# A change to a kernel

A Trainium2 kernel in raw Bass. Each change is traced through the code before it is run; then its result is given, and at the end why.

## The inputs

From the reference program:

~~~python
D_MODEL = 1024
BATCH = 1
SEQ = 256
DEPTH = 1
DEC_BATCH = 8
DEC_SEQ = 1
PAST_LEN = 2048
PAGE_SIZE = 128
N_HEADS = 16
QK_NOPE = 64
QK_ROPE = 32
QK_DIM = QK_NOPE + QK_ROPE
V_HEAD = 64
Q_LORA = 384
KV_LORA = 256
ROPE_THETA = 10000.0
CONV_CH = 1024
CONV_WIDTH = 31
CONV_BUF = CONV_WIDTH - 1
D_FF = 2816
N_BRANCH = 2
N_MOD = 9
Q_BLOCK = 128
EPS = 1e-6
IN_COLS = Q_LORA + KV_LORA + QK_ROPE + 2 * CONV_CH + N_BRANCH * D_MODEL
kernel_name = 'hybrid_mla_conformer_conv_macaron_step'
~~~

The reference program's inputs, by name, type and shape:

~~~text
x_prompt: float32 [1, 256, 1024]
x_sample: float32 [8, 1, 1024]
c_prompt: float32 [1, 1024]
c_sample: float32 [8, 1024]
cache_kv_latent: float32 [160, 128, 256]
cache_k_rope: float32 [160, 128, 32]
state_conv: float32 [8, 30, 1024]
page_table: int32 [8, 16]
w_ada: float32 [1024, 9216]
b_ada: float32 [9216]
g_norm_ffn1: float32 [1024]
w_ffn1_in: float32 [1024, 5632]
w_ffn1_out: float32 [2816, 1024]
g_norm_mix: float32 [1024]
w_in: float32 [1024, 4768]
g_q_lat: float32 [384]
w_uq: float32 [384, 16, 96]
g_q_head: float32 [96]
g_kv_lat: float32 [256]
w_uk: float32 [256, 16, 64]
w_uv: float32 [256, 16, 64]
g_k_head: float32 [96]
w_attn_out: float32 [16, 64, 1024]
w_dw: float32 [31, 1024]
b_dw: float32 [1024]
g_conv_norm: float32 [1024]
b_conv_norm: float32 [1024]
w_conv_out: float32 [1024, 1024]
w_out: float32 [1024, 1024]
g_norm_ffn2: float32 [1024]
w_ffn2_in: float32 [1024, 5632]
w_ffn2_out: float32 [2816, 1024]
~~~

## The kernel

This version passes the check below. Parts that the changes do not touch are left out, as marked.

~~~python
from contextlib import ExitStack
import numpy as np
import concourse.bass as bass
from concourse import mybir
F32 = mybir.dt.float32
F32R = mybir.dt.float32r
I32 = mybir.dt.int32
ALU = mybir.AluOpType
ACT = mybir.ActivationFunctionType
AX_X = mybir.AxisListType.X
ds = bass.ds
P = 128
D = 1024
KT = D // P
# ... lines 15 to 25 left out
FF = 2816
FT = FF // P
# ... lines 28 to 32 left out
NMOD = 9
NS = 1 + NB
# ... lines 35 to 37 left out
SLOT = 1024
Q_FFN1_IN, Q_FFN1_OUT, Q_QKV, Q_UQV, Q_GATE, Q_AO, Q_CO, Q_WO, Q_FFN2_IN, Q_FFN2_OUT, Q_END = (
# ... lines 40 to 46 stand in the diff
    0, 11, 15, 19, 27, 31, 35, 39, 50, 54)
ADA_J, ADA_W = 18, 512
# ... lines 49 to 54 stand in the diff
V_ADA, V_G1, V_GM, V_G2, V_BDW, V_GCN, V_BCN, V_GQH, V_GKH, V_N = 0, 72, 80, 88, 96, 104, 112, 120, 121, 122
B_GQL, B_GKL, B_GQH, B_GKH, B_N = 0, 384, 640, 736, 832
C_ID, C_MASK, C_ROPE, C_NEW, C_SEL, C_N = 0, 128, 512, 704, 832, 848
QUAD = 32
SUMMED = (4, 5, 3)
OUT_KTS = [(0, 4), (4, 8), (8, 12), (12, 16), (16, 19), (19, 22)]
def constants():
# ... lines 62 to 75 left out
    for g in range(P // QUAD):
        c[QUAD * g:QUAD * g + H, C_SEL:C_SEL + H] = np.eye(H, dtype=np.float32)
# ... lines 78 to 80 left out
        self.eng, self.sem, self.n, self.i, self.step = eng, sem, 0, None, 0
    def done(self, ins):
        ins.then_inc(self.sem, 1)
        self.n += 1
# ... lines 85 to 89 left out
        self.i, self.step, self.at = i, step, self.n
# ... lines 91 to 93 left out
def decoder_layer(nc, x, out):
    ctx = ExitStack()
    with ctx:
        def sem(name):
            return ctx.enter_context(nc.semaphore(name))
        base = [1152]
        def sb(name, shape, dt=F32, at=None):
            size = 4 * int(np.prod(shape[1:]))
            size = (size + 31) // 32 * 32
            if at is None:
                at = base[0]
                base[0] += size
            assert at + size <= 229344, (name, at, size)
            return nc.alloc_sbuf_tensor_at(name, shape, dt, offset=at)
# ... lines 108 to 115 left out
        const = sb("const", [P, C_N])
# ... lines 117 to 120 left out
        mod = sb("mod", [P, NMOD * KT, NS])
        amod = sb("amod", [P, 3, KT, NS])
# ... lines 123 to 125 left out
        gsg = sb("gsg", [P, 2, T], at=base[0] - 2112)
        table = sb("table", [1, PAGES], I32)
# ... lines 128 to 138 stand in the diff
        wqL = sb("wqL", [P, 2, H + D + H], F32R, at=W + 8448)
        wukH, wukL = wqH[:, :, H:H + D], wqL[:, :, H:H + D]
        wukF = sb("wukF", [P, 2, D], at=X + 41152)
        wukT = sb("wukT", [P, H // 2, KL], at=W + 16896)
        wuvF = sb("wuvF", [P, 2, D], at=W + 16896)
        yH = sb("yH", [P, KT, T], F32R, at=W)
        yL = sb("yL", [P, KT, T], F32R, at=W + 8448)
        Z = W + 25088
# ... lines 147 to 152 left out
        crow = sb("crow", [NS, D], at=o); o += 4096
# ... lines 154 to 159 left out
        aH = sb("aH", [P, FT, T], F32R, at=o); o += FT * T * 4
        aL = sb("aL", [P, FT, T], F32R, at=o); o += FT * T * 4
# ... lines 162 to 234 left out
        SCORES = [(0, 0), (2, 320)]
        PS = ctx.enter_context(nc.psum_tensor("PS", [P, 8, 512], F32))
        in_c, c_ps, csil_done = sem("in_c"), sem("c_ps"), sem("csil_done")
        in_vec, in_gain, in_wuk, in_x, in_st, in_wuv = map(
            sem, ["in_vec", "in_gain", "in_wuk", "in_x", "in_st", "in_wuv"])
        memz = sem("memz")
# ... lines 241 to 247 stand in the diff
        kT_ps, kTH_done, kTL_done, kn_ps, knsq_done, knsum_done = map(
            sem, ["kT_ps", "kTH_done", "kTL_done", "kn_ps", "knsq_done", "knsum_done"])
# ... lines 250 to 256 left out
        sg_done, prod_done, ah_done = sem("sg_done"), sem("prod_done"), sem("ah_done")
# ... lines 258 to 260 left out
        FILLED = {n: i + 1 for i, n in enumerate(
            ["lat", "k0", "k1", "k2", "wuk", "kt0", "kt1", "samples", "qabs", "zst",
             "qt0", "snew", "qt1"])}
        BY_ACT = {n: i + 1 for i, n in enumerate(
            ["k0", "k1", "k2", "v", "uq0", "uq1", "uq2", "wuk", "kt0", "kt1", "qabs", "qt0", "qt1"])}
# ... lines 266 to 268 left out
        def read(eng, n):
            eng.wait_ge(*((use_act, BY_ACT[n]) if n in BY_ACT else (use_dve, BY_DVE[n])))
# ... lines 271 to 298 left out
        def _(sp):
            def chunk(q, k, src, n_k, width, first=False):
                if first:
                    sp.wait_ge(ada_used, 1)
                else:
                    sp.wait_ge(w_lo, 4 * q + k - 3)
                sp.dma_start(raw[:, k, 0:n_k * width].rearrange("p (k n) -> p k n", k=n_k), src
                             ).then_inc(w_in[k], 16)
            def put(dst, src):
                sp.dma_start(dst, src).then_inc(written, 16)
                n_written[0] += 16
            sp.dma_start(const[:, C_ID:C_ID + P], x["const"][:, C_ID:C_ID + P]).then_inc(in_c, 16)
            sp.dma_start(crow[0:1, :], x["c_prompt"]).then_inc(in_c, 16)
            sp.dma_start(crow[1:NS, :], x["c_sample"]).then_inc(in_c, 16)
            sp.dma_start(xrow[:, :, :], x["x_prompt"].rearrange("o (t p) n -> p (o t) n", p=P)).then_inc(in_x, 16)
            sp.dma_start(xsrow[:, :], x["x_sample"].rearrange("b o n -> (b o) n")).then_inc(in_x, 16)
# ... lines 315 to 331 left out
            def sample_pages(i, s):
                for g in range(4):
                    sp.wait_ge(pg_rel, 4 * (2 * i + s) + g + 1)
                    page_group(i, s, g)
            def first_pages(s, groups):
                for g in groups:
                    sp.wait_ge(sc_ps, 4 * g + 4)
                    page_group(0, s, g)
            ada_v = wview(x["w_ada"])
            def ada_load(i, parts=range(4)):
                j, slot = ADA_ORDER[i], ADA_SLOT[i]
                if i in ADA_SLOT_FREE:
                    sp.wait_ge(ada_used, ADA_SLOT_FREE[i])
                for c in parts:
                    sp.dma_start(adaw[slot][:, 2 * c:2 * c + 2, :],
                                 ada_v[:, 2 * c:2 * c + 2, ADA_W * j:ADA_W * j + ADA_W]
                                 ).then_inc(ada_in[2 * slot + c // 2], 16)
            for i in range(ADA_FRONT):
                ada_load(i)
            def ffn_in(q0, w, first=False):
                v = wview(w)
                def quad(j, first=False, between=()):
                    for k in range(4):
                        col = (k // 2) * FF + 256 * j
                        chunk(q0 + j, k, v[:, 4 * (k % 2):4 * (k % 2) + 4, ds(col, 256)], 4, 256, first)
                        for i, c, after in between:
                            if after == k:
                                ada_load(i, (c,))
                lo_ = 0
                if first:
                    quad(0, True)
                    for j in range(1, 7):
                        i, c = ADA_FRONT + (j - 1) // 2, 2 * ((j - 1) % 2)
                        quad(j, between=((i, c, 1), (i, c + 1, 3)))
                    late_loads()
                    lo_ = 7
                with sp.Fori(lo_, FT // 2) as j:
                    quad(j)
# ... lines 370 to 390 left out
            sp.wait_ge(w_used, 4 * Q_QKV)
            sp.dma_start(wukF[:, :, :], x["w_uk"].rearrange("(k p) h d -> p k (h d)", p=P)).then_inc(in_wuk, 16)
# ... lines 393 to 404 left out
            sp.wait_ge(lat_ready, NT)
# ... lines 406 to 422 left out
            sp.wait_ge(w_lo, 4 * Q_GATE)
            ada_load(ADA_FFN)
            sp.wait_ge(w_used, 4 * Q_GATE)
            for i in range(ADA_FFN + 1, ADA_FFN + 3):
                ada_load(i)
            sp.wait_ge(zst_done, 2)
            sp.dma_start(out["conv_state_prompt"][0, :, :], zst[0:CW - 1, :]).then_inc(zst_out, 16)
            sp.dma_start(out["conv_state_sample"][:, CW - 2, :], zst[CW - 1:CW - 1 + NB, :]).then_inc(zst_out, 16)
            for i in range(ADA_FFN + 3, ADA_J):
                ada_load(i)
            sp.wait_ge(in_gain, 80)
            first_pages(0, (0, 1))
            st = x["state_conv"].rearrange("b t n -> (b t) n")
            sp.wait_ge(ada_used, ADA_J - 2)
# ... lines 437 to 443 stand in the diff
            gate_quad(0)
            with sp.Fori(1, 4) as i:
                sample_pages(i, 0)
                sample_pages(i, 1)
            with sp.Fori(1, 4) as i:
# ... lines 449 to 452 left out
            ffn_in(Q_FFN2_IN, x["w_ffn2_in"])
            ffn_out(Q_FFN2_OUT, x["w_ffn2_out"])
            for t, (t0, n) in enumerate(TILES):
                sp.wait_ge(fin_sb, t + 1)
# ... lines 457 to 460 left out
            sp.wait_ge(written, n_written[0])
            sp.wait_ge(zst_out, 32)
        @block.gpsimd
        def _(pool):
# ... lines 465 to 475 left out
            pool.wait_ge(ada_used, ADA_FFN)
# ... lines 477 to 486 left out
        def _(act):
# ... lines 488 to 492 left out
            def hi(q, k, width):
                act.wait_ge(w_in[k], 16 * q + 16)
                f(wH[:, k, 0:width], raw[:, k, 0:width], ACT.Copy).then_inc(w_hi, 1)
# ... lines 496 to 506 left out
            act.dma_start(const[:, P:C_N], x["const"][:, P:C_N]).then_inc(in_vec, 16)
            act.wait_ge(c_ps, 1)
            f(csil[:, :, :], PS[:, 3, 0:KT * NS].rearrange("p (a b) -> p a b", b=NS), ACT.Silu).then_inc(csil_done, 1)
# ... lines 510 to 513 left out
            def root(n, bank):
                act.wait_ge(ssq_ps, n + 1)
                f(rs[:, :], PS[:, bank, 0:T], ACT.Sqrt, bias=epsc[:, :], scale=1.0 / D).then_inc(root_done, 1)
            def shifted(n):
                act.wait_ge(un_done, 9 * n + 1)
                f(uH[:, :, SEQ:T], u[:, :, SEQ:T], ACT.Copy).then_inc(uh_done, 1)
                shift = (SF1, SM, SF2)[n]
                for kt in range(KT):
# ... lines 522 to 532 stand in the diff
            act.wait_ge(vec_ps, 1)
# ... lines 534 to 545 stand in the diff
            def group_squares(n, g0, g):
                act.wait_ge(g_free, g0 + g + 3)
                squares(n, (2 * g, 2 * g + 1))
            def gated_group(q, f0):
                def go(j, b):
                    for k in range(4):
                        ahead(q + j, k)
                    for m in range(2):
                        act.wait_ge(prod_done, f0 + 2 * j + m + 1)
                        f(sg[:, m, :], PS[:, b + 2 + m, 0:T], ACT.Silu).then_inc(sg_done, 1)
                    for m in range(2):
                        act.wait_ge(prod_done, f0 + 2 * j + m + 3)
                        f(aH[:, ds(2 * j + m, 1), :].rearrange("p o n -> p (o n)"), a32[:, m, :], ACT.Copy
                          ).then_inc(ah_done, 1)
                return go
            def ffn_in(q0, g0, f0):
                go = gated_group(q0, f0)
                go(0, 4 * (g0 % 2))
                with act.Fori(0, 5) as i:
                    for n in range(2):
                        go(2 * i + 1 + n, 4 * ((g0 + 1 + n) % 2))
            def ffn_out(q0, last):
                for n in range(24):
# ... lines 569 to 588 stand in the diff
            for t in (2, 0, 1):
# ... lines 590 to 597 left out
            def gate(j):
                for m in range(2):
                    act.wait_ge(prod_done, FT + 2 * j + m + 1)
                    f(gsg[:, m, :], PS[:, GLU_BANKS[j][1] + m, 0:T], ACT.Sigmoid).then_inc(sg_done, 1)
            def latent_hi():
                filled(act, "lat")
                f(latH[:, 3:5, 0:SEQ], PS[:, LAT_BANK, :].rearrange("p (a n) -> p a n", a=2), ACT.Copy).then_inc(latH_done, 1)
                f(latH[:, 0:2, 0:SEQ], PS[:, LAT_BANK + 1, :].rearrange("p (a n) -> p a n", a=2), ACT.Copy).then_inc(latH_done, 1)
                f(latH[:, 2, 0:SEQ], PS[:, LAT_BANK + 2, 0:SEQ], ACT.Copy)
                f(latH[:, :, SEQ:T], PS[:, LAT_BANK + 2, SEQ:SEQ + LT * NB].rearrange("p (a n) -> p a n", a=LT), ACT.Copy
                  ).then_inc(latH_done, 1)
            def key_rows(t):
                n = TILES[t][1]
                filled(act, f"k{t}")
                f(ktok[t][0:n, :, 0:NOPE], PS[0:n, 2 * t:2 * t + 2, :].rearrange("p a (h d) -> p (a h) d", d=NOPE),
                  ACT.Copy).then_inc(use_act, 1)
# ... lines 614 to 632 left out
            def by_head(name, dst, t, b, scale=1.0):
                filled(act, name)
                f(dst[:, :, 128 * t:128 * t + 128], PS[0:QK, b:b + 4, :].rearrange("p a (h n) -> p (a h) n", n=128),
                  ACT.Copy, scale=scale).then_inc(use_act, 1)
# ... lines 637 to 643 left out
            f(wukH, wukF[:, :, :], ACT.Copy).then_inc(wukh_done, 1)
# ... lines 645 to 675 left out
            f(wukT[:, :, :].rearrange("p a b -> p (a b)"), PS[:, 4:8, :].rearrange("p a b -> p (a b)"),
              ACT.Copy).then_inc(use_act, 1)
# ... lines 678 to 697 left out
            f(qaH[:, :, :, :], qabs[:, :, :, :], ACT.Copy).then_inc(qah_done, 1)
            filled(act, "zst")
            for j in range(2):
                i_ = f(zst[:, 512 * j:512 * j + 512], PS[0:CW - 1 + NB, 4 + j, :], ACT.Copy)
# ... lines 702 to 704 left out
            by_head("qt1", qT, 1, 4, gqk[0:QK, :])
            def state_columns(i):
                act.wait_ge(st_ps, i + 1)
                for n in range(2):
                    f(stbuf[:, 4 * n:4 * n + 4, 4 * i:4 * i + 4, :].rearrange("p f b t -> p f (b t)"),
                      PS[:, 6 + n, 0:480].rearrange("p (f c) -> p f c", f=4), ACT.Copy).then_inc(st_sb, 1)
            def turned(hd):
# ... lines 712 to 714 left out
                f(pTs[:, hd % 2, :], PS[:, 2 + hd % 2, 0:384], ACT.Copy).then_inc(pT_sb, 1)
            for hd in range(H):
# ... lines 717 to 721 left out
                f(pS[:, s, 128:384], sS[:, s, 128:384], ACT.Exp, bias=nm[:, s, 1:2], accum_out=ls[:, 1, hd:hd + 1]
# ... lines 723 to 730 stand in the diff
            def page_hi(pg, n):
                act.wait_ge(kT_ps, pg + 1)
                act.wait_ge(kn_ps, pg + 1)
                if n % 4 == 0:
                    f(krT[:, (n // 4) % 2, :], PS[:, 0, KL:KL + P], ACT.Copy)
                f(kTH[:, n % 2, :], PS[:, 0, 0:KL], ACT.Copy).then_inc(kTH_done, 1)
            def page_sq(pg, n, s, b):
# ... lines 738 to 741 left out
                bank, c = SCORES[s]
                f(S[:, s, n, :], PS[:, b0 + bank, c:c + H], ACT.Copy)
# ... lines 744 to 784 left out
            f(oT[:, :, SEQ:T], PS[:, 1, 0:64].rearrange("p (f b) -> p f b", b=NB), ACT.Copy).then_inc(os_sb, 1)
            for kt in range(KT):
# ... lines 787 to 790 left out
                f(oH[:, kt, :], oT[:, kt, :], ACT.Copy).then_inc(oh_done, 1)
# ... lines 792 to 809 left out
            for kt in range(KT):
                act.wait_ge(ysilu_done, kt + 1)
                f(yH[:, kt, :], u[:, kt, :], ACT.Copy).then_inc(yh_done, 1)
# ... lines 813 to 815 left out
            with act.Fori(0, 2) as j:
                for m in range(2):
# ... lines 818 to 820 left out
                    f(uH[:, ds(4 * j + 2 * m, 2), :], mrg[:, ds(4 * j + 2 * m, 2), :], ACT.Copy).then_inc(mh_done, 1)
# ... lines 822 to 830 left out
            ffn_in(Q_FFN2_IN, G_FFN2_IN, FT + KT)
            ffn_out(Q_FFN2_OUT, True)
            for t in range(NT):
                n = TILES[t][1]
                act.wait_ge(fin_ps, t + 1)
                f(fin[0:n, t, :].rearrange("p (a b) -> p a b", a=2), PS[0:n, 2 * t:2 * t + 2, :], ACT.Copy
                  ).then_inc(fin_sb, 1)
        @block.vector
        def _(dve):
# ... lines 840 to 848 left out
            dve.sem_inc(knsum_done, 2)
# ... lines 850 to 856 stand in the diff
                own.done(v.scalar_tensor_tensor(
                    out=amod[:, n, :, :], in0=mod[:, KT * part:KT * part + KT, :], scalar=1.0,
                    in1=vecT[:, g:g + KT].unsqueeze(2).to_broadcast([P, KT, NS]), op0=ALU.add, op1=ALU.mult))
            def half_gate(part):
                own.wait()
                m = mod[:, KT * part:KT * part + KT, :]
# ... lines 863 to 866 left out
            def prenorm(n):
# ... lines 868 to 873 left out
                own.done(v.tensor_tensor(us, us, amod[:, n, :, 1:NS], ALU.mult))
                own.wait()
                v.tensor_tensor(us, us, mod[:, shift:shift + KT, 1:NS], ALU.add).then_inc(un_done, 1)
# ... lines 877 to 882 left out
                for kt in range(KT):
                    if kt + 1 < KT:
                        scaled(kt + 1)
                    dve.wait_ge(uh_done, 9 * n + kt + 2)
# ... lines 887 to 896 stand in the diff
            for kt in range(KT):
# ... lines 898 to 901 left out
                i_ = v.tensor_copy(gbc[:, 512 * n:512 * n + w], PS[:, 4 + n, 0:w])
# ... lines 903 to 919 stand in the diff
                    dve.wait_ge(g_free, g0 + j + 2)
                    for m in range(2):
                        dve.wait_ge(sg_done, f0 + 2 * j + m + 1)
                        dve.wait_ge(ah_done, h0 + 2 * j + m + 1)
                        v.tensor_tensor(a32[:, m, :], sg[:, m, :], PS[:, b + m, 0:T], ALU.mult
                                        ).then_inc(prod_done, 1)
                    for m in range(2):
                        dve.wait_ge(ah_done, h0 + 2 * j + m + 3)
                        t = ds(2 * j + m, 1)
                        i_ = v.tensor_tensor(aL[:, t, :].rearrange("p o n -> p (o n)"), a32[:, m, :],
                                             aH[:, t, :].rearrange("p o n -> p (o n)").bitcast(F32), ALU.subtract)
                    i_.then_inc(g_free, 1)
                go(0, 4 * (g0 % 2))
                with dve.Fori(0, 4) as i:
                    for n in range(2):
# ... lines 935 to 942 stand in the diff
                    hp = h[:, t, 0:SEQ].rearrange("p o n -> p (o n)")
                    v.scalar_tensor_tensor(out=hp, in0=PS[:, b + n, 0:SEQ],
                                           scalar=mod[:, ds(gate + m + n, 1), 0:1].rearrange("p o n -> p (o n)"),
                                           in1=hp, op0=ALU.mult, op1=ALU.add)
                dve.wait_ge(g_free, g + 2)
                own.done(v.tensor_tensor(tmp8[:, :, :], PS[:, b:b + 2, SEQ:T], mod[:, ds(gate + m, 2), 1:NS], ALU.mult))
# ... lines 949 to 951 left out
            def ffn_out(q0, g0, gate, last):
                for n in range(24):
                    if not (last and n >= 20):
                        k0, k1 = OUT_KTS[(n + 4) % 6]
                        ahead(q0 + n // 4, n % 4, 256 * (k1 - k0))
# ... lines 957 to 976 stand in the diff
                ahead(q, k, LAT if q == Q_QKV else SLOT)
# ... lines 978 to 980 left out
            def rotate(dst, src, t, n, heads):
                half = ROPE // 2
                cos = const[0:n, C_ROPE + 64 * t:C_ROPE + 64 * t + 32]
                sin = const[0:n, C_ROPE + 64 * t + 32:C_ROPE + 64 * t + 64]
# ... lines 985 to 1007 left out
            def gated(j):
                dve.wait_ge(w_used, 4 * Q_GLU[j] + 4)
                for m in range(2):
                    dve.wait_ge(sg_done, FT + 2 * j + m + 1)
# ... lines 1012 to 1014 left out
                dve.wait_ge(prod_done, FT + 2 * j + 4)
# ... lines 1016 to 1061 left out
                own.wait()
                dve.sem_inc(rest_sb, 1)
# ... lines 1064 to 1070 stand in the diff
            dve.wait_ge(latH_done, 2)
            v.tensor_tensor(latL[:, 0:2, 0:SEQ], PS[:, LAT_BANK + 1, :].rearrange("p (a n) -> p a n", a=2),
                            latH[:, 0:2, 0:SEQ].bitcast(F32), ALU.subtract).then_inc(latL_done, 1)
            dve.wait_ge(latH_done, 3)
            v.tensor_tensor(latL[:, 2, 0:SEQ], PS[:, LAT_BANK + 2, 0:SEQ], latH[:, 2, 0:SEQ].bitcast(F32), ALU.subtract
                            ).then_inc(latL_done, 1)
            v.tensor_tensor(latL[:, :, SEQ:T], PS[:, LAT_BANK + 2, SEQ:SEQ + LT * NB].rearrange("p (a n) -> p a n", a=LT),
                            latH[:, :, SEQ:T].bitcast(F32), ALU.subtract).then_inc(latL_done, 1)
            own.done(v.tensor_copy(kvTn[:, :, :], PS[:, LAT_BANK + 2, SEQ + 3 * NB:SEQ + 5 * NB].rearrange(
                "p (a n) -> p a n", a=2)))
            own.done(v.tensor_copy(krTn[:, :], PS[0:ROPE, LAT_BANK + 2, SEQ + 5 * NB:SEQ + 6 * NB]))
# ... lines 1082 to 1088 stand in the diff
            own.done(v.tensor_tensor(gqkb[:, :], gbc[0:NB, B_GQH:B_GQH + QK], gbc[0:NB, B_GKH:B_GKH + QK], ALU.mult))
            own.wait()
# ... lines 1091 to 1110 left out
            read(dve, "uq2")
# ... lines 1112 to 1136 left out
            own.done(v.tensor_tensor(snew[:, :, :], snew[:, :, :],
                                     const[0:NB, C_NEW:C_NEW + 128].rearrange("p (b h) -> p b h", b=NB), ALU.add))
            own.wait()
            def mask_max(hd):
# ... lines 1141 to 1144 left out
                v.tensor_tensor(sS[:, s, :], PS[:, s, 0:384], const[:, C_MASK:C_MASK + 384], ALU.add
                                ).then_inc(masked, 1)
# ... lines 1147 to 1154 stand in the diff
                    dve.wait_ge(written, LAT_WRITTEN)
                dve.wait_ge(exp_done, 4 * g + 4)
# ... lines 1157 to 1162 left out
            for hd in range(H):
                if hd + 1 < H:
                    mask_max(hd + 1)
# ... lines 1166 to 1172 stand in the diff
                    own.wait()
            heads_out(3)
# ... lines 1175 to 1381 left out
        def _(pe):
            mm = nc.tensor.matmul
# ... lines 1384 to 1388 left out
            def pair(q, ks, kts, banks, mov, nk, norm=None, tail=None):
                for i, (dq, k) in enumerate(ks):
# ... lines 1391 to 1394 left out
                    for m in range(2):
                        for kt in range(k0, k1):
                            if norm is not None and m == 0:
                                pe.wait_ge(u_ready, (KT + 1) * norm + kt + 2)
# ... lines 1399 to 1403 left out
            for kt in range(KT):
                i_ = tr(PS[:, 3, NS * kt:NS * kt + NS], crow[:, P * kt:P * kt + P], ident[0:NS, 0:NS])
            i_.then_inc(c_ps, 1)
            pe.wait_ge(in_x, 32)
            for kt in range(KT):
# ... lines 1409 to 1411 left out
                bank = (0, 1, 4, 5)[kt % 4]
                for t in range(2):
                    tr(PS[:, bank, 128 * t:128 * t + 128], xrow[:, t, c], ident)
                tr(PS[:, bank, SEQ:T], xsrow[:, c], ident[0:NB, 0:NB]).then_inc(x_ps, 1)
            def early_squares(n, bank):
                pe.wait_ge(sq_sum, sum(SUMMED[:n + 1]))
                mm(PS[:, bank, 0:T], ones[:, :], u[:, 0, :], start=True, stop=False)
                for kt in range(SUMMED[n] + 1, KT):
# ... lines 1420 to 1446 stand in the diff
            mm(PS[:, 4, :], ones[0:1, :], grow[0:1, 0:512], start=True, stop=True)
            mm(PS[:, 5, 0:B_N - 512], ones[0:1, :], grow[0:1, 512:B_N], start=True, stop=True).then_inc(gain_ps, 1)
            pe.wait_ge(in_vec, 16 * 11)
            tr(PS[:, 7, 72:72 + V_N], vrow[0:V_N, :], ident[0:V_N, 0:V_N])
# ... lines 1451 to 1467 stand in the diff
                def go(j, b, norm=None):
                    pe.wait_ge(g_free, g0 + j + 1)
                    pair(q0 + j, ks[0], kts, b, (uH, uL), KT, norm)
                    pair(q0 + j, ks[1], kts, b + 2, (uH, uL), KT)
                go(0, 4 * (g0 % 2), norm)
                with pe.Fori(0, 5) as i:
                    for n in range(2):
                        go(2 * i + 1 + n, 4 * ((g0 + 1 + n) % 2))
            def ffn_out(q0, g0, norm=None):
# ... lines 1477 to 1502 stand in the diff
                        pe.wait_ge(g_free, g0 + 2 * j + m + 1)
                        pair(q0 + j, [(0, 2 * m), (0, 2 * m + 1)], [(0, 4), (4, 8)], 4 * ((g0 + m) % 2), mov, KT)
            ffn_in(Q_FFN1_IN, G_FFN1_IN, 0)
# ... lines 1506 to 1517 left out
                za, zb = GLU_BANKS[j]
                pair(Q_GLU[j], [(0, 2 * part), (0, 2 * part + 1)], [(0, 4), (4, 8)], zb if part == 0 else za, (uH, uL), KT)
# ... lines 1520 to 1531 stand in the diff
            for i in range(2):
                for t in range(2):
                    lat_t(PS[:, LAT_BANK + 1, SEQ * i + P * t:SEQ * i + P * t + P], t, P * i, P)
            for t in range(2):
                lat_t(PS[:, LAT_BANK + 2, P * t:P * t + P], t, 2 * P, P)
            for i in range(LT):
# ... lines 1538 to 1544 stand in the diff
            glu(1, 1)
            pe.wait_ge(wukl_done, 1)
# ... lines 1547 to 1554 stand in the diff
                    for kt in range(2):
# ... lines 1556 to 1560 left out
            for n_ in range(2):
                pe.wait_ge(w_lo, 4 * Q_UQV + n_ + 1)
                if n_ == 1:
                    read(pe, "k0")
# ... lines 1565 to 1571 left out
            for n_ in range(6):
                q, k = Q_UQV + (n_ + 2) // 4, (n_ + 2) % 4
                if n_ % 2 == 0:
                    read(pe, ("k2", "v", "uq0")[n_ // 2])
                pe.wait_ge(w_lo, 4 * q + k + 1)
                for t, (t0, n) in enumerate(TILES):
                    bank, c0 = UQ_BANKS[n_ // 2][t], 256 * (n_ % 2)
# ... lines 1579 to 1609 left out
            pe.wait_ge(sg_done, FT + 6)
# ... lines 1611 to 1613 left out
            pe.wait_ge(sg_done, FT + 8)
# ... lines 1615 to 1622 left out
            pe.wait_ge(prod_done, FT + 10)
# ... lines 1624 to 1627 left out
            read(pe, "qabs")
# ... lines 1629 to 1632 left out
            for kt in range(2):
                mm(PS[0:NB, 4, 0:128], kvTn[:, kt, :], qabs[:, :, kt, :], start=(kt == 0), stop=False)
            mm(PS[0:NB, 4, 0:128], krTn[:, :], qrT[0:ROPE, :, :].rearrange("p h b -> p b h"), start=False, stop=True
# ... lines 1636 to 1639 left out
            read(pe, "qt1")
            def scores(hd):
# ... lines 1642 to 1644 left out
                mm(PS[:, b, 0:128], qT[:, hd, 0:128], kT[:, hd, 0:128], start=True, stop=True)
                mm(PS[:, b, 128:384], qT[:, hd, 128:256], kT[:, hd, :], start=True, stop=True).then_inc(sc_ps, 1)
# ... lines 1647 to 1653 stand in the diff
                    i_ = tr(PS[:, 6 + kt // 4, 120 * (kt % 4):120 * (kt % 4) + 120],
# ... lines 1655 to 1665 left out
            def values(hd):
# ... lines 1667 to 1672 left out
                mm(PS[:, b, c], pTs[:, hd % 2, 0:128], vtok[:, 0, vc], start=True, stop=True)
                c = slice(SEQ + VH * hq, SEQ + VH * hq + VH)
                mm(PS[:, b, c], pTs[:, hd % 2, 128:256], vtok[:, 0, vc], start=True, stop=False)
                mm(PS[:, b, c], pTs[:, hd % 2, 256:384], vtok[:, 1, vc], start=False, stop=True).then_inc(pv_ps, 1)
            def denominator(b, s):
                pe.wait_ge(lsum_done, b + 1)
                mm(PS[:, 0, 448:448 + H], ones[:, :], lsum[:, s, :], start=True, stop=True).then_inc(den_ps, 1)
            def turn(use, s, n, pg, b, first):
                if n % 4 == 0:
                    pe.wait_ge(kv2_in[4 * s + n // 4], 128 * use + 128)
# ... lines 1683 to 1704 left out
            def page_values(b, s, r):
# ... lines 1706 to 1708 left out
                if r == 3:
                    mm(PS[0:H, 1, 0:KL], Pr[:, s, NPG, :], kvn[:, :], start=False, stop=False)
                for g in range(4):
                    n = 4 * r + g
                    a = slice(QUAD * g, QUAD * g + H)
                    i_ = mm(PS[a, 1, 0:KL], Pr[:, s, n, :], kv2[:, NPG * s + n, :], start=(r == 0), stop=(r == 3))
                i_.then_inc(pg_rel, 1)
            def sequence(b, s, use, first=False, last=False):
                for n in range(NPG):
                    pg = NPG * b + n
                    if n + 1 < NPG:
                        turn(use, s, n + 1, pg + 1, b, first)
                    elif not last:
                        turn(use + s, 1 - s, 0, pg + 1, b + 1, False)
# ... lines 1723 to 1729 left out
            for hd in range(H):
                if hd + 2 < H:
                    scores(hd + 2)
# ... lines 1733 to 1744 stand in the diff
                    pe.wait_ge(masked, H)
# ... lines 1746 to 1755 left out
            sequence(7, 1, 3, last=True)
# ... lines 1757 to 1827 left out
~~~

## The check

Each version is built for the chip and then run in the instruction-level simulator with its race detector on. The run must end, and the outputs must be finite and agree with the reference within bounds. A version can fail by a data race, a semaphore race, a deadlock, NaN or inf, wrong values, a read of memory that it has not written, or a refusal by the build. The simulator fills memory that was never written with NaN and refuses most reads of bytes that still belong to an earlier tile. The race detector takes semaphore waits and drains, with what follows from them, as order. Queue order serves between TensorE's matmuls and transposes, except in the row-tile case below; on another engine it does not order a compute instruction's write after an earlier compute instruction's read, whatever the distance. It also counts as data races, when nothing orders them, two engines on one PSUM bank and 32-partition quadrant, reads included; two matmuls from different row tiles of one tiling mode into one bank and quadrant; and two Pool instructions in which different Q7 cores both read or both write the same 16 partitions, the cores being counted from each operand's start partition. A wait on an engine's compute instruction covers its earlier compute instructions. Most reads of SBUF or PSUM bytes last written under another tensor's name are refused, padding included.

## Change 1, to the kernel above

~~~diff
--- before.py
+++ after.py
@@ -40,7 +40,7 @@
     0, 11, 17, 21, 25, 29, 31, 33, 35, 46, 52)
 Q_GLU = (19, 20, 23, 24)
 GLU_BANKS = ((4, 6), (4, 6), (0, 2), (2, 6))
-LAT_BANK, TURN_BANK = 0, 3
+LAT_BANK = 0
 UQ_BANKS = ((2, 3, 4), (5, 6, 7), (0, 1, 2))
 V_BANKS = (6, 0)
 G_FFN1_IN, G_FFN1_OUT, G_GLU, G_GATE, G_AO, G_CO, G_WO, G_FFN2_IN, G_FFN2_OUT, G_END = (
@@ -49,6 +49,8 @@
 ADA_ORDER = [2, 3, 0, 1, 4, 5, 8, 9, 6, 7, 10, 11, 12, 13, 14, 15, 16, 17]
 ADA_SLOT = [0, 1, 2, 3, 4, 5, 3, 4, 5, 3, 4, 5, 0, 1, 2, 0, 1, 2]
 ADA_FRONT, ADA_FFN = 4, 12
+ADA_BANK = [6, 2] * 5 + [6, 7] * 4
+ADA_BETWEEN = ((6, 7), (8,), (9,))
 ADA_SLOT_FREE = {i: max(k for k in range(i) if ADA_SLOT[k] == ADA_SLOT[i]) + 1
                  for i in range(ADA_J) if ADA_SLOT[i] in ADA_SLOT[:i]}
 SF1, CF1, GF1, SM, CM, GM, SF2, CF2, GF2 = range(NMOD)
@@ -128,11 +130,10 @@
         csil = sb("csil", [P, KT, NS])
         ident = const[:, C_ID:C_ID + P]
         sel = const[:, C_SEL:C_SEL + H]
-        sel_rows = const[:, C_SEL:C_SEL + NS]
         W = base[0]
         X = W + 25088 + 17088
         strow = sb("strow", [120, 2, D], at=ring)
-        arow = sb("arow", [P, 2, ADA_W], at=W + 16896)
+        modt = sb("modt", [P, 2, P], at=W + 16896)
         adaw = [sb(f"adaw{i}", [P, KT, ADA_W], at=a) for i, a in enumerate(
             [ring, ring + 16384, ring + 32768, W, X + 51392, X + 51392 + 16384])]
         wqH = sb("wqH", [P, 2, H + D + H], F32R, at=W)
@@ -241,7 +242,7 @@
         vec_ps, gain_ps, x_ps, st_ps = map(sem, ["vec_ps", "gain_ps", "x_ps", "st_ps"])
         vec_sb, gain_sb, x_sb, st_sb = map(sem, ["vec_sb", "gain_sb", "x_sb", "st_sb"])
         wukh_done, wukl_done = sem("wukh_done"), sem("wukl_done")
-        arow_done, at_ps = sem("arow_done"), sem("at_ps")
+        mod_turned = sem("mod_turned")
         qah_done = sem("qah_done")
         ada_in = [sem(f"ada_in{k}") for k in range(12)]
         ada_zero, ada_used, mod_done = sem("ada_zero"), sem("ada_used"), sem("mod_done")
@@ -437,7 +438,7 @@
             for i in range(2):
                 sp.dma_start(strow[:, i, :], st[120 * i:120 * i + 120, :]).then_inc(in_st, 16)
             first_pages(0, (2, 3))
-            sp.wait_ge(at_ps, ADA_J)
+            sp.wait_ge(mod_done, ADA_J)
             sp.dma_start(wuvF[:, :, :], uv).then_inc(in_wuv, 16)
             first_pages(1, range(4))
             sp.wait_ge(st_ps, 2)
@@ -522,11 +523,6 @@
                     act.wait_ge(un_done, 9 * n + kt + 2)
                     f(uH[:, kt, 0:SEQ], u[:, kt, 0:SEQ], ACT.Identity,
                       bias=mod[:, KT * shift + kt, 0:1]).then_inc(uh_done, 1)
-            def mod_row(i, bank):
-                act.wait_ge(ada_used, i + 1)
-                if i >= 2:
-                    act.wait_ge(at_ps, i - 1)
-                f(arow[:, i % 2, :], PS[:, bank, :], ACT.Copy).then_inc(arow_done, 1)
             for kt in range(KT):
                 act.wait_ge(x_sb, kt + 1)
                 squares(0, (kt,))
@@ -534,12 +530,8 @@
             f(vecT[:, :], PS[:, 7, 72:72 + V_N], ACT.Copy)
             f(wdw[:, :, :].rearrange("p a b -> p (a b)"), PS[:, 7, 200:200 + KT * CW], ACT.Copy).then_inc(vec_sb, 1)
             root(0, 0)
-            mod_row(0, 6)
-            mod_row(1, 2)
-            mod_row(2, 6)
             act.wait_ge(ada_used, 2)
             hi(0, 0, SLOT)
-            mod_row(3, 2)
             shifted(0)
             for k in range(1, 4):
                 hi(0, k, SLOT)
@@ -569,20 +561,13 @@
                     if not (last and n >= 20):
                         k0, k1 = OUT_KTS[(n + 4) % 6]
                         ahead(q0 + n // 4, n % 4, 256 * (k1 - k0))
-                    if not last and n in (5, 11):
-                        for i in range(n // 6 * 2 + 6, n // 6 * 2 + 8):
-                            mod_row(i, 6 - 4 * (i % 2))
                     if not last and n % 6 == 1 and n > 6:
                         group_squares(1, G_FFN1_OUT, n // 6 - 1)
             ffn_in(Q_FFN1_IN, G_FFN1_IN, 0)
-            mod_row(4, 6)
-            mod_row(5, 2)
             ffn_out(Q_FFN1_OUT, False)
             group_squares(1, G_FFN1_OUT, 3)
-            mod_row(10, 6)
             root(1, 2)
             shifted(1)
-            mod_row(11, 6)
             for q, k in [(Q_QKV + i // 4, i % 4) for i in range(8)]:
                 ahead(q, k, LAT if q == Q_QKV else SLOT)
             act.wait_ge(ss6_set, 1)
@@ -723,8 +708,6 @@
                   ).then_inc(exp_done, 1)
                 if hd >= 1:
                     turned(hd - 1)
-                if hd % 2 == 0 and 2 <= hd < 14:
-                    mod_row(ADA_FFN + hd // 2 - 1, 6)
                 if hd == 15:
                     state_columns(0)
             turned(H - 1)
@@ -850,7 +833,7 @@
             dve.sem_inc(g_free, 2)
             dve.sem_inc(prod_done, 2)
             for m in range(2):
-                v.memset(PS[:, 2 + 4 * m, :], 0.0).then_inc(ada_zero, 1)
+                v.memset(PS[:, ADA_BANK[m], 0:P], 0.0).then_inc(ada_zero, 1)
             def scales(n):
                 part, g = ((CF1, V_G1), (CM, V_GM), (CF2, V_G2))[n]
                 own.wait()
@@ -887,10 +870,12 @@
                     v.scalar_tensor_tensor(out=uL[:, kt, 0:SEQ], in0=u[:, kt, 0:SEQ],
                                            scalar=mod[:, shift + kt, 0:1], in1=uH[:, kt, 0:SEQ].bitcast(F32),
                                            op0=ALU.add, op1=ALU.subtract).then_inc(u_ready, 1)
-            def mod_columns(i, bank):
-                dve.wait_ge(at_ps, i + 1)
+            def mod_columns(i):
+                dve.wait_ge(ada_used, i + 1)
+                v.transpose(modt[:, i % 2, :], PS[:, ADA_BANK[i], 0:P]).then_inc(mod_turned, 1)
+                dve.wait_ge(mod_turned, i + 1)
                 t = slice(4 * ADA_ORDER[i], 4 * ADA_ORDER[i] + 4)
-                own.done(v.tensor_tensor(mod[:, t, :], PS[:, bank, 0:4 * NS].rearrange("p (a b) -> p a b", a=4),
+                own.done(v.tensor_tensor(mod[:, t, :], modt[:, i % 2, :].rearrange("p (a b) -> p a b", a=4)[:, :, 0:NS],
                                          vecT[:, t].unsqueeze(2).to_broadcast([P, 4, NS]), ALU.add))
                 own.wait()
                 dve.sem_inc(mod_done, 1)
@@ -903,17 +888,17 @@
             i_.then_inc(gain_sb, 1)
             invert(0)
             dve.wait_ge(vec_sb, 1)
-            mod_columns(0, 7)
-            mod_columns(1, 3)
+            mod_columns(0)
+            mod_columns(1)
             scales(0)
-            mod_columns(2, 7)
+            mod_columns(2)
             dve.wait_ge(ada_used, 3)
             lo(0, 0, SLOT)
-            mod_columns(3, 3)
+            mod_columns(3)
             prenorm(0)
             for k in range(1, 4):
                 lo(0, k, SLOT)
-            def ffn_in(q0, g0, f0, h0, cleared=False):
+            def ffn_in(q0, g0, f0, h0):
                 def go(j, b):
                     for k in range(4):
                         ahead(q0 + j, k)
@@ -935,8 +920,6 @@
                         go(2 * i + 1 + n, 4 * ((g0 + 1 + n) % 2))
                 for j in (9, 10):
                     go(j, 4 * ((g0 + j) % 2))
-                    if cleared:
-                        v.memset(PS[:, 2 + 4 * (j % 2), :], 0.0).then_inc(ada_zero, 1)
             def residual(m, b, gate, g):
                 for n in range(2):
                     t = ds(m + n, 1)
@@ -957,20 +940,22 @@
                     if n % 6 == 5:
                         dve.wait_ge(w_used, 4 * q0 + n + 1)
                         residual(2 * (n // 6), 4 * ((g0 + n // 6) % 2), KT * gate, g0 + n // 6)
-                        if not last and n in (5, 11):
-                            for i in range(n // 6 * 2 + 6, n // 6 * 2 + 8):
-                                mod_columns(i, 7 - 4 * (i % 2))
+                        if not last and n < 23:
+                            for i in ADA_BETWEEN[n // 6]:
+                                mod_columns(i)
                         if not last and n == 11:
                             scales(1)
             dve.sem_inc(ah_done, 2)
-            ffn_in(Q_FFN1_IN, G_FFN1_IN, 0, 0, True)
-            mod_columns(4, 7)
-            mod_columns(5, 3)
+            ffn_in(Q_FFN1_IN, G_FFN1_IN, 0, 0)
+            mod_columns(4)
+            mod_columns(5)
             half_gate(GF1)
             own.wait()
             ffn_out(Q_FFN1_OUT, G_FFN1_OUT, GF1, False)
             invert(1)
             prenorm(1)
+            mod_columns(10)
+            mod_columns(11)
             v.memset(ss6[:, :], 1.0).then_inc(ss6_set, 1)
             for i in range(8):
                 q, k = Q_QKV + i // 4, i % 4
@@ -1064,7 +1049,6 @@
             for k in range(4):
                 ahead(Q_GLU[0], k)
             gated(0)
-            mod_columns(10, TURN_BANK)
             dve.wait_ge(latH_done, 1)
             v.tensor_tensor(latL[:, 3:5, 0:SEQ], PS[:, LAT_BANK, :].rearrange("p (a n) -> p a n", a=2),
                             latH[:, 3:5, 0:SEQ].bitcast(F32), ALU.subtract).then_inc(latL_done, 1)
@@ -1082,7 +1066,6 @@
             dve.wait_ge(latL_done, 4)
             own.wait()
             dve.sem_inc(use_dve, 1)
-            mod_columns(11, TURN_BANK)
             dve.wait_ge(wukh_done, 1)
             v.tensor_tensor(wukL, wukF[:, :, :], wukH.bitcast(F32), ALU.subtract).then_inc(wukl_done, 1)
             own.done(v.tensor_tensor(gqk[:, :], vecT[:, V_GQH:V_GQH + 1], vecT[:, V_GKH:V_GKH + 1], ALU.mult))
@@ -1147,8 +1130,6 @@
                 dve.wait_ge(masked, hd + 1)
                 v.tensor_reduce(nm[:, s, 0:1], sS[:, s, 0:128], AX_X, ALU.max, negate=True)
                 v.tensor_reduce(nm[:, s, 1:2], sS[:, s, 128:384], AX_X, ALU.max, negate=True).then_inc(nmax, 1)
-            read(dve, "qt1")
-            v.memset(PS[:, 6, :], 0.0).then_inc(ada_zero, 1)
             def heads_out(g):
                 hs = slice(4 * g, 4 * g + 4)
                 if g == 0:
@@ -1166,7 +1147,7 @@
                 if hd % 4 == 1 and hd >= 5:
                     heads_out((hd - 5) // 4)
                 if hd % 2 == 1 and 3 <= hd < 15:
-                    mod_columns(ADA_FFN + (hd - 3) // 2, 7)
+                    mod_columns(ADA_FFN + (hd - 3) // 2)
                 if hd == 14:
                     half_gate(GF2)
                     scales(2)
@@ -1420,27 +1401,22 @@
                     pe.wait_ge(sq_done, KT * n + kt + 1)
                     i_ = mm(PS[:, bank, 0:T], ones[:, :], u[:, kt, :], start=False, stop=(kt == KT - 1))
                 i_.then_inc(ssq_ps, 1)
-            def mod_rows(i, bank):
+            def mod_rows(i):
                 slot, use = ADA_SLOT[i], ADA_SLOT[:i].count(ADA_SLOT[i]) + 1
-                if i >= 2 or bank == 6:
-                    pe.wait_ge(arow_done, max(i if i >= ADA_FFN - 1 else i - 1, 0))
-                for c in range(2):
-                    pe.wait_ge(ada_in[2 * slot + c], 32 * use)
+                bank = ADA_BANK[i]
+                if bank in ADA_BANK[:i]:
+                    pe.wait_ge(mod_turned, max(k for k in range(i) if ADA_BANK[k] == bank) + 1)
+                for kt in range(KT):
+                    if kt % 4 == 0:
+                        pe.wait_ge(ada_in[2 * slot + kt // 4], 32 * use)
+                    w = adaw[slot][:, kt, :].rearrange("p (t g c) -> p g t c", t=4, c=QUAD)
                     for g in range(4):
-                        i_ = mm(PS[QUAD * g:QUAD * g + NS, bank, :], csil[:, 4 * c + g, :],
-                                adaw[slot][:, 4 * c + g, :], start=(c == 0), stop=(c == 1))
+                        i_ = mm(PS[QUAD * g:QUAD * g + NS, bank, 0:P], csil[:, kt, :], w[:, g, :, :],
+                                start=(kt == 0), stop=(kt == KT - 1))
                 i_.then_inc(ada_used, 1)
-            def mod_turned(i, bank):
-                pe.wait_ge(arow_done, i + 1)
-                if i >= 2:
-                    pe.wait_ge(mod_done, i if i >= ADA_FFN - 1 else i - 1)
-                for t in range(4):
-                    i_ = mm(PS[:, bank, NS * t:NS * t + NS], arow[:, i % 2, P * t:P * t + P], sel_rows,
-                            start=True, stop=True)
-                i_.then_inc(at_ps, 1)
             pe.wait_ge(csil_done, 1)
             pe.wait_ge(ada_zero, 2)
-            mod_rows(0, 6)
+            mod_rows(0)
             pe.wait_ge(x_sb, KT)
             early_squares(0, 0)
             pe.wait_ge(in_gain, 64)
@@ -1451,17 +1427,13 @@
             for kt in range(KT):
                 i_ = tr(PS[:, 7, 200 + CW * kt:200 + CW * kt + CW], dwrow[:, P * kt:P * kt + P], ident[0:CW, 0:CW])
             i_.then_inc(vec_ps, 1)
-            mod_rows(1, 2)
+            mod_rows(1)
+            mod_rows(2)
+            mod_rows(3)
             pe.wait_ge(vec_sb, 1)
-            mod_turned(0, 7)
-            mod_turned(1, 3)
-            mod_rows(2, 6)
-            mod_turned(2, 7)
-            mod_rows(3, 2)
-            mod_turned(3, 3)
             pe.wait_ge(root_done, 1)
             pe.wait_ge(gain_sb, 1)
-            pe.wait_ge(mod_done, ADA_FRONT)
+            pe.wait_ge(mod_turned, ADA_FRONT)
             def ffn_in(q0, g0, norm):
                 ks = [(0, k) for k in range(2)], [(0, k) for k in range(2, 4)]
                 kts = [(0, 4), (4, 8)]
@@ -1477,26 +1449,18 @@
                 for i in range(2):
                     for n in range(2):
                         pe.wait_ge(g_free, g0 + 2 * i + n + 1)
-                        if norm is not None and i == n == 0:
-                            pe.wait_ge(ada_zero, 3)
-                            mod_rows(4, 6)
-                            pe.wait_ge(ada_zero, 4)
-                            mod_rows(5, 2)
-                            mod_turned(4, 7)
-                            mod_turned(5, 3)
-                        elif norm is not None and i + n < 3 and not (i == 1 and n == 1):
-                            a = 4 + 2 * (2 * i + n)
-                            mod_rows(a, 6)
-                            mod_rows(a + 1, 2)
-                            mod_turned(a, 7)
-                            mod_turned(a + 1, 3)
+                        if norm is not None:
+                            for a in ((4, 5), *ADA_BETWEEN)[2 * i + n]:
+                                if a in (4, 5):
+                                    pe.wait_ge(sg_done, FT - 7 + 2 * a)
+                                mod_rows(a)
                         ks = [((6 * n + c) // 4, (6 * n + c) % 4) for c in range(6)]
                         pair(q0 + 3 * i, ks, OUT_KTS, 4 * ((g0 + n) % 2), (aH, aL), FT,
                              tail=g0 + 2 if i == n == 0 else None)
                 if norm is not None:
-                    mod_rows(10, 6)
+                    mod_rows(10)
                     early_squares(norm, 2)
-                    mod_rows(11, 6)
+                    mod_rows(11)
             def pairs(q0, g0, mov, lo_, hi_):
                 with pe.Fori(lo_, hi_) as j:
                     for m in range(2):
@@ -1520,12 +1484,11 @@
             def lat_t(dst, t, c0, w):
                 n = TILES[t][1]
                 return tr(dst, lat[0:n, t, c0:c0 + w], ident[0:n, 0:n])
-            pe.wait_ge(arow_done, ADA_FFN)
+            pe.wait_ge(mod_turned, ADA_FFN)
             glu(0, 0)
             pe.wait_ge(lat_ready, 1)
             glu(0, 1)
             pe.wait_ge(lat_ready, NT)
-            mod_turned(10, TURN_BANK)
             for i in range(2):
                 for t in range(2):
                     lat_t(PS[:, LAT_BANK, SEQ * i + P * t:SEQ * i + P * t + P], t, QL + P * i, P)
@@ -1538,7 +1501,6 @@
                 lat_t(PS[:, LAT_BANK + 2, SEQ + NB * i:SEQ + NB * i + NB], 2, P * i, P)
             tr(PS[0:ROPE, LAT_BANK + 2, SEQ + NB * LT:SEQ + NB * LT + NB], krope[0:NB, 2, :], ident[0:NB, 0:NB]
                ).then_inc(use_ps, 1)
-            mod_turned(11, TURN_BANK)
             pe.wait_ge(sg_done, FT + 2)
             glu(1, 0)
             pe.wait_ge(g_free, G_GLU + 3)
@@ -1547,8 +1509,6 @@
             for t, (t0, n) in enumerate(TILES):
                 if t == 0:
                     read(pe, "lat")
-                if t == 1:
-                    pe.wait_ge(mod_done, ADA_FFN)
                 if t == 2:
                     pe.wait_ge(g_free, G_GLU + 4)
                 for c in range(2):
@@ -1647,7 +1607,7 @@
             def turn_state(i):
                 if i == 0:
                     pe.wait_ge(in_st, 32)
-                    pe.wait_ge(mod_done, ADA_J)
+                    pe.wait_ge(mod_turned, ADA_J)
                 else:
                     pe.wait_ge(st_sb, 2)
                 for kt in range(KT):
@@ -1733,12 +1693,8 @@
                 turn_probs(hd)
                 if hd >= 1:
                     values(hd - 1)
-                if hd % 2 == 0 and 2 <= hd < 14:
-                    mod_turned(ADA_FFN + hd // 2 - 1, 7)
                 if hd % 2 == 1 and hd < 13:
-                    if hd == 1:
-                        pe.wait_ge(ada_zero, 5)
-                    mod_rows(ADA_FFN + hd // 2, 6)
+                    mod_rows(ADA_FFN + hd // 2)
                 if hd == 14:
                     turn_state(0)
                 if hd == 15:
~~~

### Trace

1. The hunks, in order.
 - `TURN_BANK` is dropped. `ADA_BANK = [6, 2] * 5 + [6, 7] * 4` and `ADA_BETWEEN` are added.
 - `arow` (4096 bytes per partition) becomes `modt` (1024 bytes) at the same `W + 16896`; `sel_rows` goes.
 - Semaphores `arow_done` and `at_ps` are replaced by `mod_turned`.
 - SP waits `mod_done` instead of `at_ps` before the `wuvF` load.
 - ACT: `mod_row` and all its calls go.
 - DVE: the first memsets cover `0:P` of banks 6 and 2; later memsets go. `mod_columns` now transposes PSUM to `modt`, then adds. Calls 6 to 11 move.
 - PE: `mod_rows` writes `PS[QUAD*g:QUAD*g+NS, bank, 0:P]` over eight `kt`; PE's `mod_turned` function goes. `ffn_out` gets new waits on `sg_done`. Several `arow_done`, `mod_done` and `ada_zero` waits become `mod_turned` or vanish.

2. Does the new layout give the same numbers? The weight view is `"p (t g c) -> p g t c"` with t=4, c=32. Matmul g puts, at partition 32g+s and column 32t+c, the value for weight column 128t+32g+c of row s. By the Trainium skill's VectorE page, the DVE transpose works in independent 32x32 blocks, so `modt[32g+c, 32t+s]` holds it. Taking `[:, :, 0:NS]` of the (4, 32) view gives element (p, t, s) for column 128t+p, which is what `mod[:, 4*ADA_ORDER[i]+t, s]` needs. The values close.

3. Are the eight-step sums safe with four groups open in one bank? Each g has its own 32-partition quadrant. The skill's PSUM page makes the cleared region the bank times the quadrants written, so `start=(kt == 0)` of one g does not disturb another. All operands span rows from partition 0, so there is one row tile. Rows 9 to 31 of a quadrant must hold something: banks 6 and 2 are memset at the start, under `ada_zero` 2, and later hold full FFN outputs. Bank 7 is first used at i=11, after FFN output covered it. Those rows reach only unused columns of `modt`.

4. Startup order. `mod_rows(0)` uses bank 6, `mod_rows(1)` bank 2, `mod_rows(2)` waits `mod_turned` >= 1, `mod_rows(3)` waits >= 2. DVE's `mod_columns(0)` needs `vec_sb`, whose `vec_ps` PE signals before `mod_rows(1)`; it also follows `invert(0)`, which needs early squares, issued before that too. There is no cycle. DVE between columns 2 and 3 runs `lo(0, 0, SLOT)`, which needs ACT's `hi(0, 0, SLOT)`; that needs `ada_used` 2, a root and the loaded chunk, all reached. PE then waits `mod_turned` >= 4 and enters FFN1 with banks 2 and 6 already read. This closes.

5. `modt` alternation. Transpose i writes slot i%2; the previous user i-2 was read by a `tensor_tensor` that ended in `own.wait()`. The add follows `dve.wait_ge(mod_turned, i + 1)`. Each transpose fills all 128 columns under the name `modt`. Shared bytes: `wukT` is written by ACT after `act.wait_ge(ss6_set, 1)`, and the `ss6` memset stands after `mod_columns(11)`. Column 12 waits `ada_used` >= 13, issued by PE after its `qabs` reading of `wukT`. `wuvF` is loaded after `mod_done` 18. This closes.

6. Availability of parts. `scales(1)` at n=11 needs part CM=4, whose entries `ADA_ORDER` 8, 9 are i=6, 7, done at n=5. SM=3 is i=8, 9, done at n=11 and n=17, before `prenorm(1)`. This closes.

7. `ffn_out` of FFN1 on PE. At i=n=0 the tuple `((4, 5), *ADA_BETWEEN)[0]` gives a=4, 5, and before each `mod_rows(a)` stands `pe.wait_ge(sg_done, FT - 7 + 2 * a)`. What are the numbers? FT = 2816 // 128 = 22. For a=4: 22 - 7 + 8 = 23. For a=5: 22 - 7 + 10 = 25.

8. How far can `sg_done` have come by then? In FFN1, ACT runs `go(0)` and then five trips of two, so j = 0 to 10. Each `go` ends two `f(sg[:, m, :], ..., ACT.Silu).then_inc(sg_done, 1)`. First trip: 1, 2. Middle, j=5: 11, 12. Last, j=10: 21, 22. The total is 22.

9. Could some other increment raise it before, such as a preset in the left-out DVE lines? The consumers fix the count. DVE waits `sg_done, f0 + 2 * j + m + 1` with f0=0, so silu (j, m) must be exactly number 2j+m+1; a preset would let DVE read `sg` early. After FFN1, `gated` waits `FT + 2 * j + m + 1`, and FFN2 uses f0 = `FT + KT` = 30, which is 22 plus four gates of two. FFN1 therefore contributes exactly 22, and number 23 is the first sigmoid of `gate(0)`.

10. Can ACT run that sigmoid while PE stands in the wait? After `ffn_in`, ACT calls `ffn_out(Q_FFN1_OUT, False)`, `group_squares(1, G_FFN1_OUT, 3)`, then `root(1, 2)`, all before the gates. `root(1, 2)` begins `act.wait_ge(ssq_ps, n + 1)`, that is 2. The second `ssq_ps` increment comes from `early_squares(norm, 2)`, which PE issues after all the products of `ffn_out`. PE is in `ffn_out`, before `mod_rows(4)`. ACT waits on PE and PE waits on ACT.

11. Is there a way round? `group_squares` also waits `g_free` increments that DVE gives only after residuals, which need PE's FFN1-out products; DVE's `mod_columns(4)` waits `ada_used` >= 5, which PE has not issued. SP is held by `w_lo` and `ada_used` behind them. All sit at once, on every schedule. Bank 6 at that point was last read by ACT for j=9, m=0, increment 19, and bank 2 for j=10, increment 21; the waits ask four more than those.

12. Remaining places, briefly. The `ada_in` waits use c = kt // 4 with 32 per use, matching two 16-increments per half. The order of `ada_used` stays ascending, as does the DVE order of `mod_columns`. In the attention loop, bank 7 for odd i is guarded by `mod_turned`, and `turn_state` waits `mod_turned` 18. These parts lie beyond the stall anyway.

13. Weighing. Nothing found before the first FFN's output stage fails. There PE needs `sg_done` 23 while only 22 increments can exist, and the 23rd depends on PE itself. The fault is certain and is met first; the forecast is a deadlock at `mod_rows(4)`.

Verdict before the run: it deadlocks (chance of passing: 3 in 100).

### Result

The version deadlocked.

~~~text
DeadlockException: Deadlock detected!
simulate(): machine quiescent with 8 timeline(s) still parked — deadlock:
  Core 0: ACT waits for PE, PE waits for ACT.
  The program has branches, so an instruction said to be still to come may never run.
  Core 0: ACT is stuck at I-2507 (EventSemaphore, just before kernel.py:496): w_used (Sem151) is 44 and must be >= 45. PE I-8066 (Matmult, kernel.py:1369) would add 1, but comes 89 instructions after I-7972, where PE is stuck; 115 more instructions would add to it.
  Core 0: PE is stuck at I-7972 (EventSemaphore, just before kernel.py:1414): sg_done (Sem160) is 22 and must be >= 23. ACT I-2653 (Activation, kernel.py:586) would add 1, but comes 96 instructions after I-2507, where ACT is stuck; 13 more instructions would add to it.
  Core 0: PL is stuck at I-2246 (TensorTensor, kernel.py:473): sq_done (Sem154) is 8 and must be >= 10. ACT I-2531 (Activation, kernel.py:514) would add 1, but comes 16 instructions after I-2507, where ACT is stuck; 15 more instructions would add to it.
  Core 0: DVE is stuck at I-4414 (StreamTranspose, kernel.py:875): ada_used (Sem135) is 4 and must be >= 5. PE I-8005 (Matmult, kernel.py:1414) would add 1, but comes 32 instructions after I-7972, where PE is stuck; 13 more instructions would add to it.
  Core 0: SP is stuck at I-315 (DMACopy, kernel.py:347): ada_used (Sem135) is 4 and must be >= 5. PE I-8005 (Matmult, kernel.py:1414) would add 1, but comes 32 instructions after I-7972, where PE is stuck; 13 more instructions would add to 
~~~

## Trying a fix

Steps 7 to 11 found this fault. The message's PE wait, `sg_done` at 22 needing 23, is `FT - 7 + 2 * a` for a=4. ACT's own stop is `w_used`, 44 needing 45, behind PE. The constant should give 19 and 21, the increments that step 11 names.

~~~diff
--- before.py
+++ after.py
@@ -1453,5 +1453,5 @@
                             for a in ((4, 5), *ADA_BETWEEN)[2 * i + n]:
                                 if a in (4, 5):
-                                    pe.wait_ge(sg_done, FT - 7 + 2 * a)
+                                    pe.wait_ge(sg_done, FT - 11 + 2 * a)
                                 mod_rows(a)
                         ks = [((6 * n + c) // 4, (6 * n + c) % 4) for c in range(6)]
~~~

The waits become 19 for bank 6 and 21 for bank 2, both within FFN1's 22 increments and each following the last Silu read of its bank. A hidden fault behind the stall is the main risk: `early_squares` reuses bank 2 after column 9, but the last weight chunks' `w_lo` likely orders it. Bank 7's new uses also rest partly on left-out lines. A pass is expected. Chance of passing: 86 in 100.

The patched version passed the check.

The pass confirms that 19 and 21 can be reached and that the simulator finds no further fault; no chip ran it. The patch cures the fault, gives up no overlap and keeps the change. Only 21 supplies new order: `g_free` 12 already covers `sg_done` 20, so the wait for 19 is implied. The forecast's `w_lo` and bank 7 remarks were guesses at left-out lines, and no run tested either alone.

## Why change 1 failed

The deciding rule is the code's own count: an absolute wait must not ask for more than its producer can issue before that producer needs the waiter. Before the change, DVE's memsets after j=9 and j=10 and the waits for `ada_zero` 3 and 4 protected banks 6 and 2. The Trainium skill's page on debugging hangs lists unsatisfiable semaphore waits as a cause of hangs, so a chip would hang too; not run.

The trace in hindsight. Steps 7 to 10 decided it. Recounted, their numbers hold, as do "19" and "21" in step 11.

Step 11 is not borne out in "SP is held by `w_lo` and `ada_used`": the message names one wait there, `ada_used`. Step 1 is false in "Calls 6 to 11 move": `mod_columns` 6 and 7 stay after n=5 and 8 stays after n=11, so only 9, 10 and 11 move. Step 12 is too wide in "These parts lie beyond the stall anyway": the `ada_in` waits and columns 0 to 3 run before the stall.

Step 10 chose the `ssq_ps` wait in `root(1, 2)`. That wait would block too, but ACT parks earlier, on `w_used`, just before the Copy into `wH` in `hi`; the wait itself is in lines left out. The cycle is the same.

The result settles, in the simulator, that PE gets past every wait before the `sg_done` wait of `mod_rows(4)`. The pass of the patched version settles, in the simulator, the transposed layout of step 2 and the reuse of bytes in step 5.

To carry over. When a change replaces a handshake by a wait on a counter that another engine already increments, compute the wait's number for each index. Compare it with the increments that engine can issue before it needs the waiting engine.
